# A change to a kernel

A Trainium2 kernel in raw Bass. Each change is traced through the code before it is run; then its result is given, and at the end why.

## The inputs

From the reference program:

~~~python
D_MODEL = 1024
BATCH = 1
SEQ = 256
DEPTH = 2
HEAD_DIM = 64
QBLOCK = 128
ROPE_THETA = 10000.0
PLE_DIM = 256
LN_EPS = 1e-5
RMS_EPS = 1e-6
NEG = -1e30
BIG = 1e30
A_HEADS = 8
IDX_HEADS = 8
IDX_DIM = 64
DSA_TOPK_MAX = 256
B_HEADS = 8
CMP_LEN = 32
CMP_STRIDE = 16
SEL_LEN = 32
SEL_BLOCKS_MAX = 8
WINDOW = 512
C_HEADS = 16
FORGET_BIAS_INIT = 3.0
N_EXPERTS = 64
TOP_K = 8
N_GROUPS = 8
TOPK_GROUPS = 4
D_EXPERT = 256
ROUTED_SCALE = 2.5
EXPERT_BLOCK = 256
N_EVEN = (DEPTH + 1) // 2
N_ODD = DEPTH // 2
ALPHA = (2.0 * DEPTH) ** 0.25
BETA = (8.0 * DEPTH) ** -0.25
MIX_A = A_HEADS * HEAD_DIM
MIX_B = B_HEADS * HEAD_DIM
MIX_EVEN = MIX_A + MIX_B
MIX_ODD = C_HEADS * HEAD_DIM
EVEN_SPLITS = (MIX_A, HEAD_DIM, HEAD_DIM, IDX_HEADS * IDX_DIM, IDX_DIM, IDX_HEADS, MIX_B, 6 * HEAD_DIM, 3 * B_HEADS)
EVEN_COLS = sum(EVEN_SPLITS)
ODD_SPLITS = (MIX_ODD, MIX_ODD, MIX_ODD, C_HEADS)
ODD_COLS = sum(ODD_SPLITS)
kernel_name = 'hybrid_dsa_nsa_fox_moe_trunk'
~~~

The reference program's inputs, by name, type and shape:

~~~text
x: float32 [1, 256, 1024]
p: float32 [2, 1, 256, 256]
ev_w_in: float32 [1, 1024, 2144]
ev_b_gate: float32 [1, 24]
ev_cmp_pos_k: float32 [1, 32, 64]
ev_cmp_w1_k: float32 [1, 2048, 64]
ev_cmp_w2_k: float32 [1, 64, 64]
ev_cmp_pos_v: float32 [1, 32, 64]
ev_cmp_w1_v: float32 [1, 2048, 64]
ev_cmp_w2_v: float32 [1, 64, 64]
ev_w_o: float32 [1, 1024, 1024]
od_w_in: float32 [1, 1024, 3088]
od_b_f: float32 [1, 16]
od_w_o: float32 [1, 1024, 1024]
ln1_g: float32 [2, 1024]
ln1_b: float32 [2, 1024]
ln2_g: float32 [2, 1024]
ln2_b: float32 [2, 1024]
router_w: float32 [2, 1024, 64]
router_bias: float32 [2, 64]
exp_w1: float32 [2, 64, 1024, 256]
exp_w3: float32 [2, 64, 1024, 256]
exp_w2: float32 [2, 64, 256, 1024]
sh_w1: float32 [2, 1024, 256]
sh_w3: float32 [2, 1024, 256]
sh_w2: float32 [2, 256, 1024]
ple_w_gate: float32 [2, 1024, 1024]
ple_w_proj: float32 [2, 256, 1024]
ple_norm_g: float32 [2, 1024]
~~~

## The kernel

This version passes the check below. Parts that the changes do not touch are left out, as marked.

~~~python
from contextlib import ExitStack
import numpy as np
import concourse.bass as bass
from concourse import mybir
ALU = mybir.AluOpType
ACT = mybir.ActivationFunctionType
F32 = mybir.dt.float32
F32R = mybir.dt.float32r
BF16 = mybir.dt.bfloat16
AX_X = mybir.AxisListType.X
P = 128
D = 1024
DC = D // P
SEQ = 256
NT = SEQ // P
DEPTH = 2
# ... lines 17 to 49 left out
PIECE = 512
# ... lines 51 to 105 left out
def build_trunk(nc, a, out):
    with ExitStack() as ctx:
# ... lines 108 to 110 left out
        def sem(name):
            if name not in sems:
                sems[name] = ctx.enter_context(nc.semaphore(name))
            return sems[name]
        ps = ctx.enter_context(nc.psum_tensor("ps", [P, 8, 512], F32))
        ring = sb("ring", RING, SLOT)
        const = sb("const", C_END)
        x_tok = sb("x_tok", NT, D)
        xT = sb("xT", DC, SEQ)
# ... lines 120 to 127 left out
        roped = sb("roped", NT, 2048)
# ... lines 129 to 150 left out
        scores = roped[:, :, :].rearrange("p t n -> p (t n)").rearrange("p (u n) -> p u n", u=4)
        cmp_w1 = o_tok[:, :, :].rearrange("p t n -> p (t n)").rearrange("p (l f) -> p l f", l=CMP_LEN)
        h_silu_all = roped[:, 0, 0:512]
        h_all = roped[:, 0, 512:1024]
        y_acc = o_tok
# ... lines 156 to 170 left out
        xe_even = (xT[:, :, :].rearrange("p a n -> p (a n)").rearrange("p (c n) -> p c n", c=DC // 2),
# ... lines 172 to 181 left out
        shared_w2 = ((small[:, 0:PIECE], small[:, PIECE:D]), (selbias_flat, tmp_o))
        extra_w3 = proj_flat[:, NT * D:2 * NT * D].rearrange("p (c f) -> p c f", c=DC)
        extra_w1 = x_tok[:, :, :].rearrange("p t n -> p (t n)").rearrange("p (c f) -> p c f", c=DC)
        roped_flat = roped[:, :, :].rearrange("p t n -> p (t n)")
        extra_w2 = ((roped_flat[:, 2944:2944 + PIECE], roped_flat[:, 2944 + PIECE:2944 + D]),
                    (h_silu_all, router_w[:, :, :].rearrange("p c n -> p (c n)")))
        h_silu = roped[:, 0, 1536:1792]
        h_exp = roped[:, 0, 1792:2048]
# ... lines 190 to 192 left out
        chosen = roped[:, 1, 0:128].rearrange("p (t n) -> p t n", t=NT)
        place = roped[:, 1, 128:256].rearrange("p (t n) -> p t n", t=NT)
        gates_over = roped[:, 1, 256:384].rearrange("p (t n) -> p t n", t=NT)
# ... lines 196 to 203 left out
        rstd = rows[:, 42:43]
# ... lines 205 to 216 left out
        var_eps = rows[:, 488:489]
        newton = rows[:, 489:490]
# ... lines 219 to 230 left out
        proj_pieces = {
            0: [(512, 1024), (1024, 1536), (1536, 2048), (2048, EVEN_COLS), (0, 512)],
            1: [(3 * D, ODD_COLS)] + [(c, c + PIECE) for c in range(0, 3 * D, PIECE)],
# ... lines 234 to 236 left out
        for L in range(DEPTH):
# ... lines 238 to 240 left out
            for n, (c0, c1) in enumerate(proj_pieces[L % 2]):
                static_item([piece(w_in, c0, c1)], ("proj_mm", L, n))
            for n in range(2):
                static_item([piece_by_head(w_o, n * PIECE, (n + 1) * PIECE)], ("wo_mm", L, n))
# ... lines 245 to 247 left out
            static_item([((0, 2 * D), (2, D), a["ple_w_proj"][L].rearrange("(p c) n -> p c n", c=2))], ("ple_mm", L, 0))
            for n in range(2):
                static_item([piece_by_head(a["ple_w_gate"][L], n * PIECE, (n + 1) * PIECE)], ("ple_mm", L, 1 + n))
        def release_value(rel):
# ... lines 252 to 258 left out
            return sem(f"ple_mm{L}"), NT * 2 + n if n else NT
        loaded, w1_loaded_at, down_loaded_at = [], [], []
        total, w1_total, down_total = [0] * RING, [0] * RING, [0] * RING
        for k, (parts, (_, _, e)) in enumerate(items):
# ... lines 263 to 278 left out
        UP_N = DC * FE
# ... lines 280 to 288 left out
        LAST_BANK = (2, 6)
# ... lines 290 to 293 left out
        def rope_views(t, src, n, dst):
            to = o_tok if src == QA else roped
            if src == KS:
                return (proj[:, t, KS:KS + 4 * HD].rearrange("p (n q h k) -> p n q h k", n=2, q=2, h=2)[:, :, 0],
                        roped[:, t, dst * HD:(dst + 4) * HD].rearrange("p (n q h k) -> p n q h k", n=2, q=2, h=2)[:, :, 0],
# ... lines 299 to 302 left out
        def rope(eng, step, src, dst, cs, sn, tmp, rows_=P):
# ... lines 304 to 311 left out
            return eng.tensor_tensor(dst[:, :, 1, :], dst[:, :, 1, :], tmp, ALU.add)
# ... lines 313 to 319 left out
        FIRST_SCORES = (2, 2)
        def out_bank(what, g):
            return (6 if g < 2 else 7) if what == "fox" else (6 if what == "dsa" else 7)
        BRANCH = {"sel": (20, 28, VS), "win": (20, 30, VW), "dsa": (0, 8, VA)}
        def n_keys(t):
# ... lines 325 to 330 stand in the diff
            def up_load(slot, w1, w3):
                gate_load(slot, w1)
                lin_load(slot, w3)
            def gate_load(slot, w1):
                sp.dma_start(ring[:, slot, 0:UP_N], w1.rearrange(rows_of, c=DC)).then_inc(w1_loaded[slot], 16)
# ... lines 336 to 342 left out
            def shared_load(L):
# ... lines 344 to 350 left out
                for half in range(2):
                    sp.dma_start(shared_w2[1][half], rows_f[:, 1, half * PIECE:(half + 1) * PIECE]).then_inc(sem("shared_w2_loaded"), 16)
# ... lines 353 to 359 left out
            def extra_down_load(L, e):
                rows_f = a["exp_w2"][L, e].rearrange("(p f) n -> p f n", f=2)
                for f in range(2):
                    if f:
                        sp.wait_ge(sem("shared_h"), NT * (L + 1))
                    for half in range(2):
                        sp.dma_start(extra_w2[f][half], rows_f[:, f, half * PIECE:(half + 1) * PIECE]).then_inc(sem("extra_loaded"), 16)
# ... lines 367 to 372 left out
            sp.dma_start(x_tok[:, 0, :], a["x"][0, 0:P, :]).then_inc(sem("x_loaded0"), 16)
            sp.dma_start(ident, a["const"][:, C_ID:C_ID + P]).then_inc(sem("ident_loaded"), 16)
            for L in range(DEPTH):
# ... lines 376 to 378 left out
                while k < end:
                    if k == e0 + UNROLL:
                        def two_slots(s, c0, c1):
                            return ring[:, s:s + 2, c0:c1] if s + 1 < RING else ring[:, s::1 - RING, c0:c1]
                        def pair_load(i, u, halves=False):
                            s = (e0 + u) % RING
                            e = i * UNROLL + u
                            two = slice(e, e + 2) if isinstance(i, int) else bass.ds(e, 2)
# ... lines 387 to 413 left out
                            elif halves:
# ... lines 415 to 417 left out
                                for half in range(2):
                                    cols = slice(half * UP_N // 2, (half + 1) * UP_N // 2)
                                    sp.dma_start(two_slots(s, UP_N + cols.start, UP_N + cols.stop),
                                                 a["exp_w3"][L, two].rearrange("e (p c) f -> p e (c f)", c=DC)[:, :, cols])\
# ... lines 422 to 442 left out
                            for half in range(2):
                                cols = slice(half * PIECE, (half + 1) * PIECE)
                                for b in range(2):
                                    w2 = ring[:, (s + b) % RING, DOWN0:DOWN0 + 2 * D].rearrange("p (c f) -> p c f", c=2)
                                    sp.dma_start(w2[:, :, cols], a["exp_w2"][L, e + b].rearrange("(p c) f -> p c f", c=2)[:, :, cols])\
# ... lines 448 to 470 left out
                    if k == e0 + NE + 1:
                        sp.wait_ge(sem("exp_up"), L * PAIRS + PAIRS - 4)
                        sp.wait_ge(sem("gb_used"), NT * (3 * L + 1))
                        for n, row in enumerate(("ln2_g", "ln2_b")):
# ... lines 475 to 481 left out
                    elif k == 0:
# ... lines 483 to 485 left out
                        sp.dma_start(x_tok[:, 1, :], a["x"][0, P:SEQ, :]).then_inc(sem("x_loaded1"), 16)
                        sp.dma_start(slot_view(k, n, c)[:, DC // 2:DC, :], src[:, DC // 2:DC, :]).then_inc(w_loaded[0], 16)
                    else:
                        for (lo, hi), (c, n), src in parts:
                            sp.dma_start(slot_view(k, n, c), src).then_inc(w_loaded[k % RING], 16)
                    if k == 0:
                        sp.dma_start(const[:, P:C_END], a["const"][:, P:C_END]).then_inc(sem("const_loaded"), 16)
# ... lines 493 to 502 stand in the diff
            pool.wait_ge(w_loaded[1], loaded[1])
            pool.dma_start(bgate[:, :], a["ev_b_gate"][0].partition_broadcast(P)).then_inc(sem("bias_loaded"), 16)
            pool.dma_start(fox_b[:, :], a["od_b_f"][0].partition_broadcast(P)).then_inc(sem("bias_loaded"), 16)
            pe_t = qkT[:, 16, 0:2 * HD]
            pool.dma_start(pe_t[0:CMP_LEN, 0:HD], a["ev_cmp_pos_k"][0]).then_inc(sem("cmp_loaded"), 16)
# ... lines 508 to 537 left out
            for n, (src, heads, dst) in enumerate(((KA, 1, 8), (QB, 8, 20), (KS, 2, 28), (QA, 8, 0))):
# ... lines 539 to 545 left out
                ins.then_inc(sem("roped"), 1)
                pool.wait_ge(sem("roped"), n + 1)
            def rope_late_queries(part):
# ... lines 549 to 552 left out
                if part == 0:
                    pool.wait_ge(sem("proj_t1_0"), 5)
                    step(pool.tensor_tensor(tmp, q[:, :, 1, :], sn8, ALU.mult))
                elif part == 1:
                    step(pool.tensor_tensor(d, q, c.to_broadcast([P, 8, 2, 32]), ALU.mult))
                elif part == 2:
                    step(pool.tensor_tensor(d[:, :, 0, :], d[:, :, 0, :], tmp, ALU.subtract))
                else:
                    step(pool.tensor_tensor(tmp, q[:, :, 0, :], sn8, ALU.mult))
                    pool.tensor_tensor(d[:, :, 1, :], d[:, :, 1, :], tmp, ALU.add).then_inc(sem("roped"), 1)
                    pool.wait_ge(sem("roped"), 5)
            for L in range(DEPTH):
                if L:
                    load_layer(L)
                for v, (what, t, g) in enumerate(UNITS[L % 2]):
                    K = n_keys(t)
                    pool.wait_ge(sem("sc_coef"), FIRST_UNIT[L] + v + 1)
                    part = scores[:, v % 4, 0:4 * K].rearrange("p (s k) -> p s k", s=4)
                    pool.tensor_tensor(part, part, coef[:, v % 4, :].unsqueeze(2).to_broadcast([P, 4, K]), ALU.mult)\
# ... lines 572 to 574 left out
                for t in range(NT):
                    pool.wait_ge(sem("x_high"), NT * L + t + 1)
                    pool.tensor_tensor(x_lo[:, t, :].rearrange("p (c n) -> p n c", c=DC),
                                       x_tok[:, t, :].rearrange("p (n c) -> p n c", c=DC),
# ... lines 579 to 584 left out
        def _(pe):
# ... lines 586 to 592 left out
            def transpose_normed(L, t, halves=(0, 1)):
                for half in halves:
                    pe.wait_ge(sem("ln2_out"), 2 * NT * L + 2 * t + half + 1)
                    for c in range(4 * half, 4 * half + 4):
                        ins = pe.transpose(ps[:, LAST_BANK[t] + half, (c % 4) * P:(c % 4 + 1) * P],
                                           x_tok[:, t, c * P:(c + 1) * P], ident)
                    if t == 0 and half == 0:
                        ins.then_inc(sem("xT_tp_half"), 1)
                ins.then_inc(sem("xT_tp"), 1)
            def wait_chunk(j, t, c):
                if c == 0 and t == 0:
                    pe.wait_ge(sem("xT_half"), j + 1)
                elif c == (DC // 2 if t == 0 else 0):
                    wait_tile("xT", j, t)
# ... lines 607 to 610 left out
            def unit_scores(L, u):
                what, t, g = UNITS[L % 2][u]
                K = n_keys(t)
                if u >= 2:
                    pe.wait_ge(sem("sc_exp"), FIRST_UNIT[L] + u - 1)
                for j in range(2):
                    heads = [(unit_slots(g)[2 * half + j], slice(HD * half, HD * half + HD),
                              ps[:, 2 * (u % 2) + half, j * K:(j + 1) * K]) for half in range(2)]
                    for h, r, o in heads:
                        q0, k0, _ = BRANCH.get(what, (0, 2 * 8 + 2 * (h // 2), None))
                        ins = pe.matmul(o, qkT[r, (q0 + h) // 2 if what != "fox" else h // 2, t * P:(t + 1) * P],
                                        qkT[r, k0 // 2, 0:K], start=j == 0, stop=False, skip_group_check=True)
                    if what == "fox":
                        for h, r, o in heads:
                            ins = pe.matmul(o, aug_q[r, h // 2, t * P:(t + 1) * P], aug_k[r, 0:K],
                                            start=False, stop=False, skip_group_check=True)
# ... lines 627 to 630 left out
                for half in range(2):
# ... lines 632 to 636 left out
                    ins = pe.matmul(o[:, :, K - n:K], ident_bf, mask.unsqueeze(1).to_broadcast([P, 2, n]),
                                    start=False, stop=True, skip_group_check=True)
                ins.then_inc(sem("sc_mm"), 1)
            def attention(L):
# ... lines 641 to 643 left out
                for u in range(U + 4):
                    if L == 0 and u == 5:
                        pe.wait_ge(sem("roped"), 4)
# ... lines 647 to 656 left out
                    if L == 0 and u == 9:
                        pe.wait_ge(sem("roped"), 5)
# ... lines 659 to 678 left out
                    if L == 0 and u in CMP_STEP:
                        tt = CMP_STEP.index(u)
                        pe.wait_ge(sem("cmp_pT_copied"), 1)
                        for j in range(4):
                            pe.matmul(ps[:, 7, j * P:(j + 1) * P], v_bd[:, j * P:(j + 1) * P], small_pT[:, tt, :],
                                      start=False, stop=False, skip_group_check=True)
                    if u >= 4:
# ... lines 686 to 694 left out
                        opened.add((bank, t))
                        c0 = (2 * g % 4) * P
                        for c in range(t + 1):
                            if what == "fox":
                                for j in range(2):
                                    for half in range(2):
                                        h = unit_slots(g)[2 * half + j]
                                        ins = pe.matmul(ps[half * HD:(half + 1) * HD, bank, c0 + j * P:c0 + (j + 1) * P],
                                                        v_fox[:, c, h * HD:(h + 1) * HD], probs[:, 2 * half + j, c, :],
                                                        start=first and c == 0 and j == 0, stop=c == t, skip_group_check=True)
                            else:
                                for half in range(2):
                                    ins = pe.matmul(ps[half * HD:(half + 1) * HD, bank, c0:c0 + 2 * P],
                                                    proj[:, c, BRANCH[what][2]:BRANCH[what][2] + HD],
                                                    probs[:, 2 * half:2 * half + 2, c, :],
                                                    start=first and c == 0, stop=c == t, skip_group_check=True)
# ... lines 711 to 727 left out
            def router(L, t):
                wait_tile("xT", 3 * L + 1, t)
# ... lines 730 to 762 left out
            for L in range(DEPTH):
                if L % 2 == 0:
# ... lines 765 to 767 left out
                    def project_first():
# ... lines 769 to 781 left out
                        wait_tile("xT", 3 * L, 0)
# ... lines 783 to 788 left out
                        wait_tile("xT", 3 * L, 1)
# ... lines 790 to 870 left out
                    pe.wait_ge(sem("roped"), 3)
# ... lines 872 to 876 left out
                else:
                    kf, kq = first_item[L], first_item[L] + 1
                    for t in range(NT):
# ... lines 880 to 889 left out
                        for b in range(4):
                            if b == 2 and t == 0:
                                pe.wait_ge(sem(f"ple_out{L - 1}"), 4)
# ... lines 893 to 988 left out
                def gather(o, j, bank=0, halves=(0, 1)):
                    if j == 0:
                        pe.wait_ge(sem("sel_built"), o + (O0 + 1))
                    for c in halves:
                        by_tile = ps[:, bank + c, :].rearrange("p (e t s) -> p e t s", e=8, t=NT)
                        for t in range(NT):
                            for part in (x_hi, x_lo):
                                ins = pe.matmul(by_tile[:, :, t, :], part[:, t, (2 * j + c) * P:(2 * j + c + 1) * P],
                                                sel[:, t, :].rearrange("p (e s) -> p e s", e=8),
                                                start=(part is x_hi), stop=(part is x_lo), skip_group_check=True)
# ... lines 999 to 1062 left out
                def exp_down(m, par, first, by_half=False):
# ... lines 1064 to 1073 left out
                    def down_rows(b, f, half):
                        if m in (RING // 2, AGAIN // 2) and b == 0:
                            return extra_w2[f][half]
                        return views[b][:, f, half * PIECE:(half + 1) * PIECE]
# ... lines 1078 to 1091 left out
                def tile_rows(t):
                    return slice(t * SLOTS, (t + 1) * SLOTS)
                def scatter(m, half, par, bank=6):
# ... lines 1095 to 1102 left out
                    for part in (y_hi, y_lo):
                        for t in range(NT):
                            ins = pe.matmul(ps[:, bank + t, :], selT[tile_rows(t), par, :],
                                            part[tile_rows(t), half * PIECE:(half + 1) * PIECE],
                                            start=(part is y_hi), stop=(part is y_lo))
# ... lines 1108 to 1164 left out
                for half in range(2):
                    cols = slice(half * PIECE, (half + 1) * PIECE)
# ... lines 1167 to 1170 left out
                    for t in range(NT):
                        rows_t = tile_rows(t)
                        if half == 0:
                            for part in (y_hi, y_lo):
                                ins = pe.matmul(ps[:, LAST_BANK[t] + half, :], selT[rows_t, 1, :], part[rows_t, cols],
                                                start=(part is y_hi), stop=(part is y_lo))
                        else:
                            ins = pe.matmul(ps[:, LAST_BANK[t] + half, :], selT[rows_t, 1, :].bitcast(F32),
                                            y_last[rows_t, :], start=True, stop=True)
                        ins.then_inc(sem("scattered_half") if half == 0 else sem("scattered"), 1)
                with pe.If(flag > 0):
# ... lines 1182 to 1184 left out
                    for t in range(NT):
                        for c in range(DC):
                            ins = pe.transpose(ps[:, 2 * t + c // 4, (c % 4) * P:(c % 4 + 1) * P], x_tok[:, t, c::DC], ident)
# ... lines 1188 to 1199 left out
                for t in range(NT):
                    for half in range(2):
                        for c in range(2):
                            ins = pe.matmul(ps[:, PLE_BANK[t] + half, :], ple_pT[:, c, t * P:(t + 1) * P],
                                            w[:, c, half * PIECE:(half + 1) * PIECE], start=(c == 0), stop=(c == 1))
                    ins.then_inc(sem(f"ple_mm{L}"), 1)
                transpose_normed(L, 0)
                for t in range(NT):
                    for n in range(2):
                        if n == 1 and t == 1 and L + 1 < DEPTH:
                            pe.wait_ge(sem(f"ple_out{L}"), 2)
                            transpose_tile(x_tok, 0)
# ... lines 1212 to 1225 stand in the diff
                if t == 0:
                    act.wait_ge(sem("xT_tp_half"), count // NT + 1)
                    act.activation(xT[:, 0:4, 0:P], ps[:, banks[0], :].rearrange("p (c n) -> p c n", c=4),
                                   ACT.Copy).then_inc(sem("xT_half"), 1)
                act.wait_ge(sem("xT_tp"), count + t + 1)
                c0 = 4 if t == 0 else 0
                act.activation(xT[:, c0:c0 + 4, t * P:(t + 1) * P],
                               ps[:, banks[t] + c0 // 4, :].rearrange("p (c n) -> p c n", c=4),
                               ACT.Copy).then_inc(sem(name), 1)
            def attention(L):
                units = UNITS[L % 2]
                U, B = len(units), FIRST_UNIT[L]
                for u in range(U + 4):
                    if L == 0 and u == 0:
                        act.wait_ge(sem("gate_z"), 1)
                        act.activation(gate_sig, gate_sig, ACT.Exp, scale=-1.0).then_inc(sem("gate_e"), 1)
                    if u < U:
                        what, t, g = units[u]
                        K = n_keys(t)
# ... lines 1245 to 1263 left out
                    for n, (bank, t, last, c0) in enumerate(OUTS[L]):
                        if n % 2 == 0 and u == last + 4:
                            act.wait_ge(sem("pv_mm"), B + last + 1)
                            act.activation(xT[:, c0:c0 + 4, t * P:(t + 1) * P],
                                           ps[:, bank, :].rearrange("p (c n) -> p c n", c=4), ACT.Copy).then_inc(sem("oT_act"), 1)
            def copy_queries(t):
                act.wait_ge(sem("qkT_tp"), len(QKT_BATCHES) + t + 1)
                act.activation(qkT[:, 0:4, t * P:(t + 1) * P], ps[:, 5, :].rearrange("p (c n) -> p c n", c=4),
                               ACT.Copy, scale=SCALE).then_inc(sem("qkT_copied"), 1)
            def copy_pairs(m, scale=1.0):
                blocks, bank = QKT_BATCHES[m]
                n = len(blocks)
                act.wait_ge(sem("qkT_tp"), m + 1)
                act.activation(qkT[:, blocks[0]:blocks[0] + n, :],
                               ps[:, bank:bank + 2, :].rearrange("p b (c n) -> p (b c) n", c=2)[:, 0:n, :],
                               ACT.Copy, scale=scale).then_inc(sem("qkT_copied"), 1)
            rs_count = [0]
# ... lines 1281 to 1287 stand in the diff
                    copy_T("xT_act", tp, t)
                tp += NT
                if L % 2 == 0:
                    def copy_tile(j, t):
                        c0, c1 = proj_pieces[0][j]
                        act.wait_ge(sem(f"proj_mm{L}"), 2 * j + t + 1)
# ... lines 1294 to 1306 left out
                    def duplicate(name, need, src):
                        act.wait_ge(sem(name), need)
                        if src == 28:
                            two = roped[:, :, src * HD:(src + 4) * HD].rearrange("p t (n q d) -> p t n q d", n=2, q=2)
                            act.activation(two[:, :, :, 1], two[:, :, :, 0], ACT.Copy).then_inc(sem("dup"), 1)
                            return
                        act.activation(roped[:, :, (src + 1) * HD:(src + 2) * HD], roped[:, :, src * HD:(src + 1) * HD],
# ... lines 1314 to 1324 left out
                    duplicate("roped", 1, 8)
                    index_relu(2)
                    duplicate("roped", 3, 28)
                    act.wait_ge(sem("cmp_h"), 1)
                    act.activation(small[0:HD, 160:160 + N_CMP], ps[0:HD, 4, 0:N_CMP], ACT.Exp, scale=-1.0)
                    act.activation(small[0:HD, 176:176 + N_CMP], ps[0:HD, 5, 0:N_CMP], ACT.Exp, scale=-1.0)\
# ... lines 1331 to 1336 left out
                else:
# ... lines 1338 to 1340 left out
                    act.activation(fox_t, fox_t, ACT.Exp, scale=-1.0).then_inc(sem("fox_e"), 1)
                    act.wait_ge(sem("fox_e"), 1)
                    act.activation(fox_t, fox_t, ACT.Ln, bias=1.0).then_inc(sem("fox_ln"), 1)
                    for j in range(4):
                        act.wait_ge(sem(f"proj_mm{L}"), NT + 2 * j + 1)
                        act.activation(qkT[:, 4 * j:4 * j + 2, :], ps[:, 2 * j % 4, :], ACT.Copy, scale=SCALE if j < 2 else 1.0)\
                           .then_inc(sem(f"proj_t0_{L}"), 1)
                    for j in range(2):
                        act.wait_ge(sem(f"proj_mm{L}"), NT + 8 + 2 * j + 1)
                        act.activation(v_fox[:, 0, j * PIECE:(j + 1) * PIECE], ps[:, 4 + 2 * j, :], ACT.Copy)\
# ... lines 1351 to 1356 left out
                def x_high(t):
                    act.wait_ge(sem("ln1_out"), NT * L + t + 1)
                    act.activation(x_hi[:, t, :].rearrange("p (c n) -> p c n", c=DC),
                                   x_tok[:, t, :].rearrange("p (n c) -> p c n", c=DC), ACT.Copy).then_inc(sem("x_high"), 1)
                def router_exp(t):
                    act.wait_ge(sem("router_mm"), NT * L + t + 1)
                    act.activation(sig[:, t, :], ps[:, 6 + t, 0:NE], ACT.Exp, scale=-1.0).then_inc(sem("router_e"), 1)
                def y_begin(t):
                    act.activation(y_acc[:, t, :], x_tok[:, t, :], ACT.Copy, scale=ALPHA).then_inc(sem("y_begun"), 1)
# ... lines 1366 to 1414 left out
                def y_high_by_half(m):
                    act.wait_ge(sem("scattered"), 2 * m + 2 * M0)
                    act.wait_ge(sem("down_half"), L + 1)
                    act.activation(y_hi[:, 0:PIECE], ps[:, 4, :], ACT.Copy).then_inc(sem("y_high_half"), 1)
# ... lines 1419 to 1438 left out
                for j, bank in enumerate((0, 6, 4, 0)):
# ... lines 1440 to 1454 left out
                with act.If(flag > 0):
                    act.wait_ge(sem(f"over_xT_tp{L}"), 1)
                    for t in range(NT):
                        ins = act.activation(xT[:, :, t * P:(t + 1) * P],
# ... lines 1459 to 1464 left out
                copy_T("xT_act", tp, 0, LAST_BANK)
                for t in range(NT):
                    act.wait_ge(sem(f"ple_mm{L}"), t + 1)
                    act.activation(roped[:, t, 0:D], ps[:, PLE_BANK[t]:PLE_BANK[t] + 2, :], ACT.Square,
                                   accum_out=ple_ss[:, t:t + 1]).then_inc(sem("ple_sq"), 1)
                rsqrt_guess()
                copy_T("xT_act", tp, 1, LAST_BANK)
                tp += NT
                rsqrt_guess()
# ... lines 1474 to 1485 stand in the diff
            rs_count = [0]
            chain = sem("dve_step")
            def seq(ins):
                step[0] += 1
                ins.then_inc(chain, 1)
                dve.wait_ge(chain, step[0])
            def copy_T(name, count, bank=2):
                for t in range(1, NT):
                    dve.wait_ge(sem("xT_tp"), count + t + 1)
                    dve.tensor_copy(xT[:, 4:8, t * P:(t + 1) * P],
                                    ps[:, bank + 1, :].rearrange("p (c n) -> p c n", c=4))\
                       .then_inc(sem(name), 1)
            def topk_round(n):
                t = n // 8
                K = n_keys(t)
                s = selbias[:, t, 0:K]
                causal = const[:, C_CAUSAL + SEQ - K:C_CAUSAL + SEQ]
                if n % 8 == 0:
                    seq(dve.scalar_tensor_tensor(s, s, IDX_SCALE, causal, ALU.mult, ALU.add))
                seq(dve.max(best8, s))
                seq(dve.match_replace(s, best8, s, TAKEN))
                if n % 8 == 7:
                    seq(dve.tensor_scalar(s, s, TAKEN, 1.0, ALU.is_equal, ALU.subtract))
                    dve.scalar_tensor_tensor(selected_bf[t], s, -NEG, causal, ALU.mult, ALU.add).then_inc(sem("selected"), 1)
            def branch_gates():
                dve.wait_ge(sem("gate_e"), 1)
                seq(dve.tensor_scalar(gate_sig, gate_sig, 1.0, None, ALU.add))
                seq(dve.reciprocal(gate_sig, gate_sig))
            def cmp_probs():
                dve.wait_ge(sem("cmp_e"), 1)
                seq(dve.tensor_reduce(cmp_m, cmp_all, AX_X, ALU.add))
# ... lines 1517 to 1523 left out
            def compressed_max():
                dve.wait_ge(sem("cmp_sc"), 1)
                for t in range(NT):
                    ins = dve.scalar_tensor_tensor(
# ... lines 1528 to 1530 left out
                        ALU.mult, ALU.add)
                seq(ins)
                seq(dve.tensor_reduce(cmp_m, cmp_all, AX_X, ALU.max, negate=True))
                dve.tensor_tensor(cmp_all, cmp_all, cmp_m.unsqueeze(2).to_broadcast([P, 16, CMP_PAD]), ALU.add)\
                   .then_inc(sem("cmp_sub"), 1)
            def unit_max(L, u):
                K = n_keys(UNITS[L % 2][u][1])
# ... lines 1538 to 1543 left out
            def attention(L):
                units = UNITS[L % 2]
                U, B = len(units), FIRST_UNIT[L]
                for u in range(U + 4):
# ... lines 1548 to 1577 left out
                    for n, (bank, t, last, c0) in enumerate(OUTS[L]):
                        if n % 2 == 1 and u == last + 4:
                            dve.wait_ge(sem("pv_mm"), B + last + 1)
                            dve.tensor_copy(xT[:, c0:c0 + 4, t * P:(t + 1) * P],
                                            ps[:, bank, :].rearrange("p (c n) -> p c n", c=4)).then_inc(sem("oT_dve"), 1)
            def rsqrt(v, scale, eps):
                variance(v, scale, eps)
# ... lines 1585 to 1597 stand in the diff
                s = sig[:, t, :]
                dve.wait_ge(sem("router_e"), NT * L + t + 1)
                seq(dve.tensor_scalar(s, s, 1.0, None, ALU.add))
                seq(dve.reciprocal(s, s))
                seq(dve.tensor_tensor(sb_, s, router_b[:, :], ALU.add))
# ... lines 1603 to 1605 left out
                seq(dve.tensor_tensor(gscore, gmax[:, :, 0], gmax[:, :, 1], ALU.add))
# ... lines 1607 to 1612 left out
                seq(dve.scalar_tensor_tensor(sb3, gm, -NEG, sb3, ALU.mult, ALU.add))
# ... lines 1614 to 1618 left out
                seq(dve.tensor_reduce(rstd, g1, AX_X, ALU.add))
                seq(dve.reciprocal(rstd, rstd))
                dve.tensor_scalar(g1, g1, rstd, ROUTED_SCALE, ALU.mult, ALU.mult).then_inc(sem("router_dve"), 1)
# ... lines 1622 to 1626 left out
            def normed(L, which, t, src, loaded_rows, need):
# ... lines 1628 to 1630 left out
                seq(dve.scalar_tensor_tensor(x_tok[:, t, :], src[:, t, :], mean_var[:, 0:1], gb_row[:, 0, :], ALU.subtract, ALU.mult))
                rsqrt_end()
                for half in range(1 if which == 1 else 2):
                    cols = slice(0, D) if which == 1 else slice(half * PIECE, (half + 1) * PIECE)
                    seq(dve.scalar_tensor_tensor(x_tok[:, t, cols], x_tok[:, t, cols], rstd, gb_row[:, 1, cols], ALU.mult, ALU.add))
                    dve.engine_nop().then_inc(sem(f"ln{which}_out"), 1)
                dve.engine_nop().then_inc(sem("gb_used"), 1)
            def first_norm(L):
                for t in range(NT):
                    for half in range(2):
                        xs = x_tok[:, t, half * PIECE:(half + 1) * PIECE]
# ... lines 1642 to 1644 left out
                        seq(dve.scalar_tensor_tensor(xs, xs, ALPHA, ps[:, 2 * t + half, :], ALU.mult, ALU.add))
                        seq(dve.bn_stats(stats[:, t, half, :], xs))
                    normed(L, 1, t, x_tok, sem("gb_loaded"), 32 * (2 * L + 1))
            def second_norm(L, t):
                normed(L, 2, t, y_acc, sem("ln2_loaded"), 32 * (L + 1))
# ... lines 1650 to 1652 left out
            for L in range(DEPTH):
# ... lines 1654 to 1658 left out
                if L % 2 == 0:
# ... lines 1660 to 1666 left out
                    def compressed_blocks():
# ... lines 1668 to 1671 left out
                        for half in range(2):
                            rows_l = slice(half * CMP_STRIDE, (half + 1) * CMP_STRIDE)
                            ins = dve.tensor_tensor(cmp_blk[:, rows_l, :], strides[:, :, half:half + N_CMP],
                                                    peT[:, rows_l].unsqueeze(2).to_broadcast([P, CMP_STRIDE, N_CMP]), ALU.add)
                        ins.then_inc(sem("cmp_blk"), 1)
                    def compressed_silu():
                        dve.wait_ge(sem("cmp_exp"), 1)
                        seq(dve.tensor_scalar(small[0:HD, 160:192], small[0:HD, 160:192], 1.0, None, ALU.add))
# ... lines 1680 to 1683 left out
                    for n in range(NT * HEADS):
                        t, h = n // HEADS, n % HEADS
                        K = n_keys(t)
# ... lines 1687 to 1690 left out
                        else:
                            ins = dve.scalar_tensor_tensor(selbias[:, t, 0:K], relu_buf[:, n % 8, 0:K], w,
                                                           selbias[:, t, 0:K], ALU.mult, ALU.add)
# ... lines 1694 to 1720 left out
                    dve.tensor_tensor(gate_sig.rearrange("p (t n) -> p t n", t=NT), proj[:, :, GB:GB + 24],
                                      bgate[:, :].unsqueeze(1).to_broadcast([P, NT, 24]), ALU.add).then_inc(sem("gate_z"), 1)
# ... lines 1723 to 1729 left out
                else:
# ... lines 1731 to 1733 left out
                    dve.tensor_tensor(z.rearrange("p (t n) -> p t n", t=NT), ps[:, 4, 0:NT * FOX_HEADS].rearrange("p (t n) -> p t n", t=NT),
                                          fox_b[:, :].unsqueeze(1).to_broadcast([P, NT, FOX_HEADS]), ALU.add)\
# ... lines 1736 to 1759 left out
                    seq(dve.scalar_tensor_tensor(d2, d2, is_part[1], d1, ALU.mult, ALU.add))
                    seq(dve.scalar_tensor_tensor(d3, d3, is_part[2], d2, ALU.mult, ALU.add))
                    dve.tensor_scalar(aug_k, d3, is_k, is_q, ALU.mult, ALU.add)
                    seq(dve.tensor_scalar(aug_d, d3, is_q, is_k, ALU.mult, ALU.add))
# ... lines 1764 to 1766 left out
                    for j in range(2):
# ... lines 1768 to 1770 left out
                        dve.tensor_copy(v_fox[:, 1, j * PIECE:(j + 1) * PIECE], ps[:, 4 + 2 * j + 1, :])\
# ... lines 1772 to 1786 left out
                def one_hot(dst, o):
                    cols = slice(8 * o, 8 * o + 8) if isinstance(o, int) else bass.ds(8 * o, 8)
                    for t in range(NT):
                        own = (dst[:, t, :].rearrange("p (e s) -> p e s", e=8) if dst is sel else
                               dst[:, :, t, :].rearrange("p u (b s) -> p u b s", b=2))
                        slots = place[:, t, cols]
# ... lines 1793 to 1823 left out
                def add_y(m, half, bank=6):
                    ys = y_acc[:, :, half * PIECE:(half + 1) * PIECE]
# ... lines 1826 to 1830 left out
                    dve.tensor_tensor(ys, ps[:, bank:bank + 2, :], ys, ALU.add).then_inc(sem("y_added"), 1)
# ... lines 1832 to 1835 left out
                def add_shared(q):
                    cols = slice(q % 2 * PIECE, (q % 2 + 1) * PIECE)
                    ys = y_acc[:, q // 2, cols]
                    dve.wait_ge(sem("shared_down"), 4 * L + q + 1)
                    dve.tensor_tensor(ys, ps[:, 1, :], ys, ALU.add).then_inc(sem("shared_added"), 1)
                    dve.wait_ge(sem("shared_added"), 4 * L + q + 1)
                def y_low_by_half(m):
                    dve.wait_ge(sem("y_high_half"), L + 1)
                    dve.tensor_tensor(y_lo[:, 0:PIECE], ps[:, 4, :], y_hi[:, 0:PIECE], ALU.subtract).then_inc(sem("y_split"), 1)
                def add_last(t, half):
                    bank = LAST_BANK[t]
                    ys = y_acc[:, t, half * PIECE:(half + 1) * PIECE]
                    if half == 0:
                        dve.wait_ge(sem("scattered_half"), NT * L + t + 1)
                        seq(dve.tensor_tensor(ys, ps[:, bank + half, :], ys, ALU.add))
                    else:
                        dve.wait_ge(sem("scattered"), 2 * (M0 + PAIRS - 1) + t + 1)
                        dve.tensor_tensor(ys, ps[:, bank + half, :], ys, ALU.add).then_inc(sem("y_added"), 1)
                        dve.wait_ge(sem("y_added"), 2 * (M0 + PAIRS - 1) + t + 1)
                def stats_of(t, half):
                    seq(dve.bn_stats(stats[:, t, half, :], y_acc[:, t, half * PIECE:(half + 1) * PIECE]))
                def dve_step(m, o, u, build=True, build_bf=True, add=True, second=6):
                    if add and second:
# ... lines 1859 to 1863 left out
                    if add and not second:
# ... lines 1865 to 1867 left out
                    if add:
# ... lines 1869 to 1884 left out
                dve_step(0, 0, 0, add=False)
# ... lines 1886 to 1900 left out
                with dve.If(flag > 0):
                    for t in range(NT):
                        dve.tensor_tensor(x_tok[:, t, :].rearrange("p (n c) -> p n c", c=DC),
                                          x_hi[:, t, :].rearrange("p (c n) -> p n c", c=DC).bitcast(F32),
                                          x_lo[:, t, :].rearrange("p (c n) -> p n c", c=DC).bitcast(F32), ALU.add).then_inc(sem(f"over_h{L}"), 1)
                    with dve.Fori(0, NE) as e:
# ... lines 1907 to 1909 left out
                        for t in range(NT):
                            ins = dve.scalar_tensor_tensor(y_acc[:, t, :], ps[:, 2 * t:2 * t + 2, :].rearrange("p b n -> p (b n)"),
                                                           gates_over[:, t, bass.ds(e, 1)], y_acc[:, t, :], ALU.mult, ALU.add)
                        ins.then_inc(sem(f"over_added{L}"), 1)
                    dve.wait_ge(sem(f"over_added{L}"), NE)
                    for half in range(2):
                        dve.bn_stats(stats[:, 0, half, :], y_acc[:, 0, half * PIECE:(half + 1) * PIECE])                           .then_inc(sem(f"over_added{L}"), 1)
# ... lines 1917 to 1922 left out
                copy_T("xT_dve", tp, LAST_BANK[1])
                tp += NT
                for t in range(NT):
                    dve.wait_ge(sem("ple_sq"), NT * L + t + 1)
                    rsqrt(ple_ss[:, t:t + 1], 1.0 / D, RMS_EPS)
                    dve.wait_ge(sem("gb_loaded"), 32 * (2 * L + 2))
                    seq(dve.scalar_tensor_tensor(y_acc[:, t, :], ps[:, PLE_BANK[t]:PLE_BANK[t] + 2, :].rearrange("p b n -> p (b n)"),
                                                 rstd, gb_row[:, 0, :], ALU.mult, ALU.mult))
# ... lines 1931 to 1941 stand in the diff
        'ple_w_proj', 'ple_norm_g']
def kernel(**inputs):
    import numpy as _np
    import concourse.bacc as _bacc
    from concourse import mybir as _mybir
# ... lines 1947 to 1957 left out
~~~

## The check

Each version is built for the chip and then run in the instruction-level simulator with its race detector on. The run must end, and the outputs must be finite and agree with the reference within bounds. A version can fail by a data race, a semaphore race, a deadlock, NaN or inf, wrong values, a read of memory that it has not written, or a refusal by the build. The simulator fills memory that was never written with NaN and refuses most reads of bytes that still belong to an earlier tile.

## Change 1, to the kernel above

~~~diff
--- before.py
+++ after.py
@@ -325,6 +325,11 @@
             return (t + 1) * P
         def unit_slots(g):
             return [4 * g + 2 * j + parity for parity in range(2) for j in range(2)]
+        def out_parts(L, t, half):
+            whole = slice(half * PIECE, (half + 1) * PIECE)
+            if L + 1 < DEPTH or t + 1 < NT or half == 0:
+                return [whole]
+            return [slice(c, c + PIECE // 2) for c in range(whole.start, whole.stop, PIECE // 2)]
         @block.sync
         def _(sp):
             rows_of = "(p c) f -> p (c f)"
@@ -493,10 +498,10 @@
                     k += 1
             for t in range(NT):
                 for half in range(2):
-                    sp.wait_ge(sem(f"ple_out{DEPTH - 1}"), 2 * t + half + 1)
-                    cols = slice(half * PIECE, (half + 1) * PIECE)
-                    sp.dma_start(out[0, t * P:(t + 1) * P, cols], x_tok[:, t, cols]).then_inc(sem("out_stored"), 16)
-            sp.wait_ge(sem("out_stored"), 32 * NT)
+                    for n, cols in enumerate(out_parts(DEPTH - 1, t, half)):
+                        sp.wait_ge(sem(f"ple_out{DEPTH - 1}"), 2 * t + half + n + 1)
+                        sp.dma_start(out[0, t * P:(t + 1) * P, cols], x_tok[:, t, cols]).then_inc(sem("out_stored"), 16)
+            sp.wait_ge(sem("out_stored"), 32 * NT + 16)
         @block.gpsimd
         def _(pool):
             pool.memset(small[:, 0:1024], 0.0).then_inc(sem("small_zero"), 1)
@@ -1212,14 +1217,16 @@
                         if t == 0:
                             wait_item(pe, kp + 1 + n)
                         w = slot_view(kp + 1 + n, PIECE, DC)
-                        for c in range(DC):
-                            if n == 1 and t == 0 and c == DC - 2:
-                                transpose_normed(L, 1)
-                            if n == 0:
-                                wait_chunk(3 * L + 2, t, c)
-                            ins = pe.matmul(ps[:, LAST_BANK[t] + n, :], xT[:, c, t * P:(t + 1) * P], w[:, c, :],
-                                            start=(c == 0), stop=(c == DC - 1))
-                        ins.then_inc(sem(f"ple_mm{L}"), 1)
+                        for part in out_parts(L, t, n):
+                            cols = slice(part.start - n * PIECE, part.stop - n * PIECE)
+                            for c in range(DC):
+                                if n == 1 and t == 0 and c == DC - 2:
+                                    transpose_normed(L, 1)
+                                if n == 0:
+                                    wait_chunk(3 * L + 2, t, c)
+                                ins = pe.matmul(ps[:, LAST_BANK[t] + n, cols], xT[:, c, t * P:(t + 1) * P], w[:, c, cols],
+                                                start=(c == 0), stop=(c == DC - 1), skip_group_check=True)
+                            ins.then_inc(sem(f"ple_mm{L}"), 1)
         @block.scalar
         def _(act):
             def copy_T(name, count, t, banks=(0, 2)):
@@ -1281,7 +1288,7 @@
             def rsqrt_guess():
                 rs_count[0] += 1
                 act.wait_ge(sem("var_ready"), rs_count[0])
-                act.activation(rstd, var_eps, ACT.Sqrt).then_inc(sem("rstd_guess"), 1)
+                act.activation(rstd, var_eps, ACT.Sqrt, scale=-2.0).then_inc(sem("rstd_guess"), 1)
             tp = 0
             for L in range(DEPTH):
                 for t in range(1 if L else 0, NT):
@@ -1474,12 +1481,13 @@
                 rsqrt_guess()
                 for t in range(NT):
                     for half in range(2):
-                        act.wait_ge(sem(f"ple_mm{L}"), NT + 2 * t + half + 1)
-                        act.wait_ge(sem("ple_sq"), NT * (L + 1))
                         if t == 1 and half == 1 and L + 1 < DEPTH:
                             copy_T("xT_act", tp, 0)
-                        act.activation(roped[:, t, half * PIECE:(half + 1) * PIECE], ps[:, LAST_BANK[t] + half, :], ACT.Sigmoid)\
-                           .then_inc(sem("ple_sig"), 1)
+                        for n, cols in enumerate(out_parts(L, t, half)):
+                            act.wait_ge(sem(f"ple_mm{L}"), NT + 2 * t + half + n + 1)
+                            act.wait_ge(sem("ple_sq"), NT * (L + 1))
+                            act.activation(roped[:, t, cols], ps[:, LAST_BANK[t] + half, cols.start - half * PIECE:cols.stop - half * PIECE],
+                                           ACT.Sigmoid).then_inc(sem("ple_sig"), 1)
         @block.vector
         def _(dve):
             step = [0]
@@ -1585,13 +1593,12 @@
                 rsqrt_end()
             def variance(v, scale, eps):
                 rs_count[0] += 1
-                dve.tensor_scalar(var_eps, v, scale, eps, ALU.mult, ALU.add).then_inc(sem("var_ready"), 1)
+                dve.tensor_scalar(var_eps, v, -0.5 * scale, -0.5 * eps, ALU.mult, ALU.add).then_inc(sem("var_ready"), 1)
             def rsqrt_end():
                 dve.wait_ge(sem("rstd_guess"), rs_count[0])
                 seq(dve.reciprocal(rstd, rstd))
                 seq(dve.tensor_scalar(newton, rstd, rstd, var_eps, ALU.mult, ALU.mult))
-                seq(dve.tensor_scalar(newton, newton, -0.5, 1.5, ALU.mult, ALU.add))
-                seq(dve.tensor_tensor(rstd, rstd, newton, ALU.mult))
+                seq(dve.scalar_tensor_tensor(rstd, newton, 1.5, rstd, ALU.add, ALU.mult))
             def choose(L, t):
                 if t == 0:
                     dve.wait_ge(sem("layer_loaded"), 48 * (L + 1))
@@ -1931,11 +1938,11 @@
                     dve.engine_nop().then_inc(sem("gb_used"), 1)
                 for t in range(NT):
                     for half in range(2):
-                        cols = slice(half * PIECE, (half + 1) * PIECE)
-                        dve.wait_ge(sem("ple_sig"), 2 * NT * L + 2 * t + half + 1)
-                        seq(dve.tensor_tensor(y_acc[:, t, cols], y_acc[:, t, cols], roped[:, t, cols], ALU.mult))
-                        dve.tensor_tensor(x_tok[:, t, cols], x_tok[:, t, cols], y_acc[:, t, cols], ALU.add)\
-                           .then_inc(sem(f"ple_out{L}"), 1)
+                        for n, cols in enumerate(out_parts(L, t, half)):
+                            dve.wait_ge(sem("ple_sig"), 2 * NT * L + 2 * t + half + n + 1)
+                            seq(dve.tensor_tensor(y_acc[:, t, cols], y_acc[:, t, cols], roped[:, t, cols], ALU.mult))
+                            dve.tensor_tensor(x_tok[:, t, cols], x_tok[:, t, cols], y_acc[:, t, cols], ALU.add)\
+                               .then_inc(sem(f"ple_out{L}"), 1)
 _INS = ['x', 'p', 'ev_w_in', 'ev_b_gate', 'ev_cmp_pos_k', 'ev_cmp_w1_k', 'ev_cmp_w2_k', 'ev_cmp_pos_v',
         'ev_cmp_w1_v', 'ev_cmp_w2_v', 'ev_w_o', 'od_w_in', 'od_b_f', 'od_w_o', 'ln1_g', 'ln1_b', 'ln2_g', 'ln2_b',
         'router_w', 'router_bias', 'exp_w1', 'exp_w3', 'exp_w2', 'sh_w1', 'sh_w3', 'sh_w2', 'ple_w_gate',
~~~

### Trace

1. The hunks in order.
- Hunk 1 adds `out_parts`: one 512-column slice, except for L=1, t=1, half=1, where it gives [512:768] and [768:1024].
- Hunk 2 (sync) stores the output per part. It touches `ple_out1`, `out_stored` and `x_tok`, and the final wait becomes `32 * NT + 16`.
- Hunk 3 (PE) runs the gate matmuls per part into `ps[:, LAST_BANK[t] + n, cols]`, adds `skip_group_check=True`, and increments `ple_mm{L}` once per part.
- Hunk 4 (ACT) gives the Sqrt `scale=-2.0`.
- Hunk 5 (ACT) runs the Sigmoid per part, with waits on `ple_mm{L}` and `ple_sq`. The `copy_T` call now precedes those waits.
- Hunk 6 (DVE) stores `var_eps` times -0.5 and shortens the Newton step from four instructions to three.
- Hunk 7 (DVE) runs the gate product and residual add per part, with `ple_sig` and `ple_out{L}`.

2. Arithmetic, hunks 4 and 6. Let w = v·scale + eps. Now `var_eps` = -0.5·w. The activation computes sqrt(-2·(-0.5·w)) = sqrt(w), whose argument is positive, so no NaN arises. With r = 1/sqrt(w), `newton` = r·r·(-0.5·w), and `scalar_tensor_tensor(rstd, newton, 1.5, rstd, ALU.add, ALU.mult)` gives (1.5 - 0.5·w·r²)·r. The old chain gave the same expression. All operands are `[P,1]` columns of `rows` in SBUF from partition 0, which is legal for DVE. Each step stays inside `seq`, so the read of `newton` follows its write. Any other reader of `var_eps` would stand in lines left out.

3. Counts on `ple_mm{L}`. The projection matmuls give 1 and 2. For L=0 the gate groups give 3, 4, 5, 6 and ACT waits `NT + 2*t + half + n + 1` = 3, 4, 5, 6, as before. For L=1 they give 3 (t0,n0), 4 (t0,n1), 5 (t1,n0), 6 (t1,n1, bank columns 0:256) and 7 (t1,n1, columns 256:512). ACT waits 3, 4, 5, 6, 7. Every wait is met by one increment from a single engine. `release_value` returns `NT * 2 + n` for the gate items, which is 5 and 6 for item indices 1 and 2. For L=1 the value 6 now arrives one part early, but the gate items of the last layer are the last of the printed static items. Whether any load reuses that ring slot is decided in lines left out.

4. Counts on `ple_sig` and `ple_out`. `ple_sig` reaches 4 after L=0. For L=1 DVE waits 4 + 2t + half + n + 1 = 5, 6, 7, 8, 9, and ACT increments five times, up to 9. `ple_out1` reaches 5, and sync waits 1, 2, 3, 4, 5. The waits `pe.wait_ge(sem(f"ple_out{L}"), 2)` and `ple_out{L - 1}` ≥ 4 concern only `ple_out0`, which still ends at 4. The counts agree throughout.

5. Stores. Five DMAs at 16 each give 80, and `32 * NT + 16` = 80. The wait is for the full total, so partial counts cannot satisfy it. The store of `x_tok[:, 1, 512:768]` waits on `ple_out1` ≥ 4, which is carried by the add that writes those columns. The next DVE add writes [768:1024], bytes disjoint from that store. This hunk is sound.

6. DVE neighbours in the last two parts. Part 0 multiplies `y_acc[:, 1, 512:768]` under `seq` and adds into `x_tok[:, 1, 512:768]`. Part 1 works on [768:1024] of `y_acc`, `roped` and `x_tok`. ACT's second Sigmoid writes `roped[:, 1, 768:1024]` while DVE may read `roped[:, 1, 512:768]`, which are disjoint SBUF bytes. No hazard appears here.

7. The moved `copy_T("xT_act", tp, 0)`, L=0 only. It formerly ran after `ple_mm0` ≥ 6 and now runs before that wait. Does it overwrite `xT` under a matmul or read a bank under a writer? It writes `xT[:, 0:4, 0:128]` and `xT[:, 4:8, 0:128]`, after `xT_tp_half` and `xT_tp`. Those come from `transpose_tile(x_tok, 0)`, issued at t=1, n=1 before that trip's matmuls and after all t=0 matmuls, the only gate readers of `xT[:, c, 0:128]`. The Trainium skill, "PSUM — Partial Sum Buffer", states that matmuls start and complete in program order, so the transpose's increment covers them. The t=1, n=1 matmuls read `xT[:, c, 128:256]` and write bank 7, while the copy reads banks 0 and 1. The `ple_sq` wait was already passed at t=0. The body of `transpose_tile` is left out. On the printed lines the move is safe.

8. Accumulation flags in bank 7 (`LAST_BANK[1] + 1` = 7), L=1. Part 0 writes columns 0:256 with `start` at c=0 and ends at c=7. Part 1 then starts on columns 256:512. That start clears the written-bits of the whole bank but not the data, and part 0 accumulates no further. The sums stay right if they are read undisturbed. `transpose_normed(L, 1)` fires at t=0, n=1, where there is one part, so it still runs once. `wait_chunk` runs only at n=0, also with one part.

9. Concurrent access to bank 7, L=1, t=1. After part 0's eighth matmul, `ple_mm1` becomes 6. ACT passes `act.wait_ge(sem("ple_mm1"), 6)`. Its `ple_sq` ≥ 4 wait was met earlier, so it reads `ps[:, 7, 0:256]`. PE goes directly on to part 1, eight matmuls writing `ps[:, 7, 256:512]`. Is there any wait between the parts on PE? `wait_item` needs t == 0 and stands outside the part loop. `wait_chunk` needs n == 0, and `transpose_normed` needs t == 0. None applies, so PE never waits on `ple_sig` ≥ 8. ACT's read is not held until `ple_mm1` = 7 either, since only the second Sigmoid waits for 7. Both accesses cover all 128 partitions of one 2 KiB bank. The Trainium skill, "PSUM — Partial Sum Buffer", states that two engines on the same bank and quadrant at once collide even at disjoint columns, and that guarding must be by bank, not by address. The first Sigmoid and the eight matmuls of part 1 are unordered in bank 7: a PSUM bank conflict.

10. Contrast with the passing code. There one group filled all of bank 7 and the Sigmoid waited for `ple_mm1` ≥ 6, its last matmul, with no later PE write. The split removes exactly that ordering.

11. Build legality. A matmul output of 256 fp32 columns within one bank is allowed, and `w[:, c, cols]` is an ordinary slice. No buffer or semaphore is added, so space does not change.

12. Weighing. The arithmetic is equivalent, the semaphore counts match, and no wait is left unreachable. The single fault is in step 9, and it is structural: no schedule has an edge between ACT's read of `ps[:, 7, 0:256]` and PE's writes to `ps[:, 7, 256:512]`. It is met at the very end of layer 1. The bytes are disjoint, so a pass remains possible only if the conflict is not tracked by bank. The forecast is a data race in the form of a PSUM bank conflict on bank 7.

Verdict before the run: it fails with a data race (chance of passing: 14 in 100).

### Result

The version failed with a data race.

~~~text
PsumBankConflict: PSUM bank conflict (core 0): Activation READ(ps) and the earlier PE WRITE(ps) both use PSUM bank 7, partitions 0-31, and nothing orders them: the earlier instruction is PE instruction #5764 and engine Activation is only synchronized with PE instructions through #5756.
Prior Instruction I-7786 :  PE Matmult out=[dt.float32@ps_set+3840:[[4096, 128], [1, 256]]] in=[dt.float32@ring_set+9984:[[24576, 128], [1, 256]], dt.float32@xT_set+1920:[[2048, 128], [1, 128]]] start_tensor_calc=False stop_tensor_calc=True tile_size=(128, 128) tile_position=(0, 0)  update:S[ple_mm1]++1
Current Instruction I-8934 : ACT Activation wait:S[ple_sq]>=4 out=[dt.float32@roped_set+2560:[[4096, 128], [1, 256]]] in=[dt.float32@ps_set+3584:[[4096, 128], [1, 256]], 0, 1, 0] func=ActivationFunctionType.Sigmoid  update:S[ple_sig]++1
~~~

## Trying a fix

Step 9 found this fault. The PE write at `ps_set+3840` is bank 7, columns 256:512; the Activation reads 0:256. PE #5756 versus #5764 are part 1's eight matmuls. A repair that preserves the overlap needs another bank; bank 2 is free after the first layer-1 Sigmoid.

~~~diff
--- before.py
+++ after.py
@@ -1218,5 +1218,8 @@
                             wait_item(pe, kp + 1 + n)
                         w = slot_view(kp + 1 + n, PIECE, DC)
-                        for part in out_parts(L, t, n):
+                        for i, part in enumerate(out_parts(L, t, n)):
+                            bank = LAST_BANK[0] if i else LAST_BANK[t] + n
+                            if i:
+                                pe.wait_ge(sem("ple_sig"), 2 * NT * L + 1)
                             cols = slice(part.start - n * PIECE, part.stop - n * PIECE)
                             for c in range(DC):
@@ -1225,5 +1228,5 @@
                                 if n == 0:
                                     wait_chunk(3 * L + 2, t, c)
-                                ins = pe.matmul(ps[:, LAST_BANK[t] + n, cols], xT[:, c, t * P:(t + 1) * P], w[:, c, cols],
+                                ins = pe.matmul(ps[:, bank, cols], xT[:, c, t * P:(t + 1) * P], w[:, c, cols],
                                                 start=(c == 0), stop=(c == DC - 1), skip_group_check=True)
                             ins.then_inc(sem(f"ple_mm{L}"), 1)
@@ -1487,5 +1490,6 @@
                             act.wait_ge(sem(f"ple_mm{L}"), NT + 2 * t + half + n + 1)
                             act.wait_ge(sem("ple_sq"), NT * (L + 1))
-                            act.activation(roped[:, t, cols], ps[:, LAST_BANK[t] + half, cols.start - half * PIECE:cols.stop - half * PIECE],
+                            bank = LAST_BANK[0] if n else LAST_BANK[t] + half
+                            act.activation(roped[:, t, cols], ps[:, bank, cols.start - half * PIECE:cols.stop - half * PIECE],
                                            ACT.Sigmoid).then_inc(sem("ple_sig"), 1)
         @block.vector
~~~

PE fills bank 2 only after `ple_sig` reaches 5, when the t=0, half=0 Sigmoid has read it; the first split Sigmoid reads bank 7 alone. Its increment needs `ple_mm1` at 3, so the new wait closes no cycle, and all counts stay unchanged. `PLE_BANK` values are left out, but the transposes already placed in bank 2 make an overlap unlikely. The remaining risk is a fault hidden behind this one, such as another reader of `var_eps`. Chance of passing: 88 in 100.

The patched version passed the check.

The run confirms that no unordered access to bank 7 is left and that the `ple_sig` wait closes no cycle; the patched version was not run on a chip. The patch cures the fault and keeps the overlap. Holding the first split Sigmoid until `ple_mm1` ≥ 7 would also mend it, but gives that overlap up. "PE #5756 versus #5764 are part 1's eight matmuls" is off by one: #5756 ends part 0, and part 1 is #5757 to #5764. The forecast's `PLE_BANK` remark guessed at left-out lines.

## Why change 1 failed

The rule, from the Trainium skill, "PSUM — Partial Sum Buffer", and applied by the message: two engines must not use one bank and quadrant unordered, even at disjoint columns. Before the change one group filled the bank, and the Sigmoid waited for that group's last matmul.

On a chip (not run) an overlap of the two would, by that page, raise `PSUM_COLLISION`, and the colliding read mostly returns wrong data.

The trace in hindsight. Step 9 decided it, and it holds. The message settles step 12's doubt: the check tracks by bank, not by bytes. The patched version keeps the rsqrt arithmetic, the counts and the moved `copy_T`, so in the simulator its pass agrees with steps 2, 3, 4, 5 and 7, though no run tested those hunks alone. Three steps rested on left-out lines: 2 (other readers of `var_eps`), 3 (reuse of the ring slot after `release_value` 6) and 7 (the body of `transpose_tile` and its bank use).

To carry over. When a matmul group is split by columns so that a reader can start on the first part, check whether the later part writes the same PSUM bank and quadrant with nothing to order it against that reader. If the later part moves to another bank, check that its writes are ordered after the last use of that bank and quadrant by another engine.
